# A change to a kernel

A Trainium2 kernel in Tile. Each change is traced through the code before it is run; then its result is given, and at the end why.

## The inputs

From the reference program:

~~~python
D_MODEL = 1024
BATCH = 1
SEQ = 2048
DEPTH = 1
DEC_BATCH = 8
DEC_SEQ = 8
PAST_LEN = 2048
PAGE_SIZE = 128
HEAD_DIM = 64
MIX_WIDTH = D_MODEL
A_W = MIX_WIDTH // 2
B_W = MIX_WIDTH - A_W
H_ATTN = A_W // HEAD_DIM
H_RWKV = B_W // HEAD_DIM
BRANCHES = ((128, 1), (512, 4), (2048, 16))
MAX_WINDOW = 2048
MAX_DIL = 16
Q_BLOCK = 128
NUM_BUCKETS = 32
MAX_DISTANCE = 2048
LORA_W = 64
LORA_A = 64
LORA_G = 160
N_SHIFT = 3 * B_W + LORA_W + LORA_A + LORA_G
N_IN = 3 * A_W + N_SHIFT
D_FF = 4 * D_MODEL
RMS_EPS = 1e-6
GN_EPS = 64e-5
NEG_INF = -1e30
kernel_name = 'hybrid_dilated_attn_rwkv7_step'
f32 = jnp.float32
_drawn_inputs = setup_inputs
def setup_inputs(seed: int = 0) -> dict:
    key = jax.random.key(seed)
    ks = jax.random.split(key, 32)
    L = DEPTH
    lw = min(MAX_WINDOW, PAST_LEN)
    nrm = lambda kk, shape, s: jax.random.normal(kk, shape, f32) * s
    return {
        'x_prompt': nrm(ks[0], (BATCH, SEQ, D_MODEL), 1.0),
        'x_sample': nrm(ks[1], (DEC_BATCH, DEC_SEQ, D_MODEL), 1.0),
        'cache_k_win': nrm(ks[2], (L, DEC_BATCH, lw, H_ATTN, HEAD_DIM), 1.0),
        'cache_v_win': nrm(ks[3], (L, DEC_BATCH, lw, H_ATTN, HEAD_DIM), 1.0),
        'state_wkv': nrm(ks[4], (L, DEC_BATCH, H_RWKV, HEAD_DIM, HEAD_DIM), 0.3),
        'state_shift': nrm(ks[5], (L, DEC_BATCH, N_SHIFT), 1.0),
        'bias_table': nrm(ks[6], (NUM_BUCKETS, H_ATTN), 0.5),
        'ln1_g': 1.0 + nrm(ks[7], (L, D_MODEL), 0.02),
        'w_in': nrm(ks[8], (L, D_MODEL, N_IN), D_MODEL ** -0.5),
        'q_norm_g': 1.0 + nrm(ks[9], (L, HEAD_DIM), 0.02),
        'k_norm_g': 1.0 + nrm(ks[10], (L, HEAD_DIM), 0.02),
        'mu_shift': jax.random.uniform(ks[11], (L, N_SHIFT), f32),
        'w0': jax.random.uniform(ks[12], (L, B_W), f32, -6.0, 1.0),
        'w_lora2': nrm(ks[13], (L, LORA_W, B_W), 0.1),
        'a0': nrm(ks[14], (L, B_W), 0.5),
        'a_lora2': nrm(ks[15], (L, LORA_A, B_W), 0.1),
        'g_lora2': nrm(ks[16], (L, LORA_G, B_W), LORA_G ** -0.5),
        'k_k': 0.85 + nrm(ks[17], (L, B_W), 0.05),
        'k_a': 1.0 + nrm(ks[18], (L, B_W), 0.05),
        'r_k': nrm(ks[19], (L, H_RWKV, HEAD_DIM), 0.1),
        'lnx_g': 1.0 + nrm(ks[20], (L, B_W), 0.02),
        'lnx_b': nrm(ks[21], (L, B_W), 0.02),
        'w_out': nrm(ks[22], (L, D_MODEL, D_MODEL), D_MODEL ** -0.5),
        'ln2_g': 1.0 + nrm(ks[23], (L, D_MODEL), 0.02),
        'w_mlp1': nrm(ks[24], (L, D_MODEL, D_FF), D_MODEL ** -0.5),
        'w_mlp2': nrm(ks[25], (L, D_FF, D_MODEL), D_FF ** -0.5),
    }
def setup_inputs(seed=0):
    import zlib
    import numpy as np
    out = dict(_drawn_inputs(seed))
    spreads = {}
    factors = {'q_norm_g': 154.715,
     'lnx_g': 21.77,
     'lnx_b': 23.059,
     'ln2_g': 9.632,
     'bias_table': 7.164,
     'r_k': 5.125}
    for name, (base, spread) in spreads.items():
        noise = np.random.default_rng([zlib.crc32(name.encode()), seed]).standard_normal(out[name].shape)
        drawn = base * np.exp(spread * noise) if base else spread * noise
        out[name] = __import__('jax').numpy.asarray(drawn.astype(out[name].dtype))
    for name, factor in factors.items():
        out[name] = (out[name] * factor).astype(out[name].dtype)
    return out
~~~

## The kernel

This version passes the check below. Parts that the changes do not touch are left out, as marked.

~~~python
from contextlib import ExitStack
import math
import numpy as np
import concourse.bass as bass
import concourse.tile as tile
from concourse import mybir
F32 = mybir.dt.float32
F32R = mybir.dt.float32r
AF = mybir.ActivationFunctionType
ALU = mybir.AluOpType
AX = mybir.AxisListType
PSUM = bass.MemoryType.PSUM
DRAM = bass.MemoryType.DRAM
P = 128
D = 1024
KT = D // P
T = 2048
NS = 64
NG = 4
GT = 512
UT = 256
C = 32
DECAY = math.exp(-0.5)
NEG = -1e30
def bc(ap, axis, n):
    a = ap.unsqueeze(axis)
    shape = list(a.shape)
    shape[axis] = n
    return a.broadcast_to(shape)
def host_inputs(inp):
# ... lines 31 to 47 left out
    def fm(a, n):
        z = np.zeros(n * P, np.float32)
        z[:a.size] = np.asarray(a).ravel()
        return f(z.reshape(n, P).T)
# ... lines 52 to 55 left out
    out["qkg"] = f(np.stack([np.tile(inp["q_norm_g"][0], 2), np.tile(inp["k_norm_g"][0], 2)], 1))
    out["lw"] = f(inp["w_lora2"][0])
    out["la"] = f(inp["a_lora2"][0])
    out["lg"] = f(inp["g_lora2"][0])
    ss = np.zeros((15 * P, 8), np.float32)
    ss[:1824] = inp["state_shift"][0].T
    out["shift0"] = f(ss.reshape(15, P, 8).transpose(1, 0, 2))
    s0 = inp["state_wkv"][0].transpose(3, 0, 1, 2).reshape(64, 8, 4, 2, 64)
    out["wkv0"] = f(s0.transpose(3, 0, 1, 2, 4).reshape(P, 8, 4, 64))
    out["ident"] = np.eye(P, dtype=np.float32)
    ii = np.arange(P)
    out["blk1"] = f((ii[:, None] // 64) == (ii[None, :] // 64))
    out["sel2"] = f((ii[:, None] // 64) == np.arange(2)[None, :])
    s = np.arange(64)[:, None] % 32
    t = np.arange(64)[None, :]
    m = np.where(t < 32, s < t, s <= t - 32)
    out["cmask"] = f(np.concatenate([m, m], 0))
    out["eye2"] = f(np.concatenate([np.eye(64), np.eye(64)], 0))
    tab = np.concatenate([np.asarray(inp["bias_table"]), np.ones((1, 8))], 0)
    out["btab"] = f(tab)
    out["oneh"] = _onehot()
    sl = np.zeros((16, 4, P), np.float32)
    for ty in range(2):
# ... lines 79 to 83 left out
    for g in range(4):
        for ty in range(2):
            for c in range(4):
                d2[:, g, ty, 4 * ty + c] = pp[:, 0] // 8 == 4 * g + c
    out["mcon"] = f(np.concatenate([pp // 32 == np.arange(4), pp % 32 == np.arange(32), pp % 8 == np.arange(8), d2.reshape(P, 256)], 1))
    out["wsel"] = sl
    kc, vc = inp["cache_k_win"][0], inp["cache_v_win"][0]
# ... lines 91 to 99 left out
def _bucket(dist):
    dist = np.maximum(dist, 0)
    large = 16 + (np.log(np.maximum(dist, 1) / 16) / math.log(2048 / 16) * 16).astype(np.int32)
    return np.where(dist < 16, dist, np.minimum(large, 31)).astype(np.int32)
BRANCH = ((128, 1), (512, 4), (2048, 16))
def _onehot():
    z = np.zeros((33, 3, 384), np.float32)
    for b, (w, d) in enumerate(BRANCH):
        for x in range(384):
            j = 255 - x
            if 0 <= j <= 128:
                z[_bucket(np.array(j * d)), b, x] = 1
            else:
                z[32, b, x] = NEG
    return z
def _sample_onehot():
    z = np.zeros((33, 3 * 528 + 1544), np.float32)
    def put(col, dist, d):
        j = dist // d
        if dist % d == 0 and 0 <= j <= 128:
            z[_bucket(np.array(dist)), col] = 1
        else:
            z[32, col] = NEG
# ... lines 123 to 128 left out
OUTS = {
# ... lines 130 to 138 left out
def build(tc, I, O, dbg=None, upto=9):
    nc = tc.nc
    ctx = ExitStack()
    with ctx:
        _build(ctx, tc, nc, I, O, dbg or {}, upto)
def _build(ctx, tc, nc, I, O, dbg, upto):
    V, S, PE, G = nc.vector, nc.scalar, nc.tensor, nc.gpsimd
    def stt(out, in0, scalar, in1, op0, op1):
        V.scalar_tensor_tensor(out=out, in0=in0, scalar=scalar, in1=in1, op0=op0, op1=op1)
    def tsc(out, in0, s1, s2, op0, op1):
        V.tensor_scalar(out, in0, s1, s2, op0, op1)
    def tt(out, a, b, op):
        V.tensor_tensor(out, a, b, op)
    def act(out, in_, func, bias=0.0, scale=1.0, **kw):
        S.activation(out, in_, func, bias=bias, scale=scale, **kw)
    def pool(**kw):
        if kw.get("space") is not DRAM:
            kw["reuse_waits"] = "tile"
        return tc.tile_pool(**kw)
    const = ctx.enter_context(pool(name="const", bufs=1))
    dram = ctx.enter_context(pool(name="dram", bufs=1, space=DRAM))
    dat = ctx.enter_context(pool(name="dat", bufs=2, space=DRAM))
    ident = const.tile([P, P], F32, name="ident")
    nc.sync.dma_start(out=ident, in_=I["ident"])
    ones = const.tile([P, P], F32, name="ones")
    G.memset(ones, 1.0)
    mhalf = const.tile([P, 32], F32, name="mhalf")
    G.memset(mhalf, -0.5)
    ph1 = ExitStack()
    c1 = ph1.enter_context(pool(name="c1", bufs=1))
    def cload(name, shape=None, eng=nc.sync):
        t = c1.tile(list(I[name].shape) if shape is None else shape, F32, name="c_" + name)
        eng.dma_start(out=t, in_=I[name])
        return t
    blk1 = cload("blk1")
    ln1 = cload("ln1")
    mu = cload("mu")
    pv = const.tile(list(I["pv"].shape), F32, name="c_pv")
    nc.sync.dma_start(out=pv, in_=I["pv"])
    qkg = cload("qkg")
    sel2 = cload("sel2")
    cmask = cload("cmask")
    rmask = c1.tile([P, 256], mybir.dt.bfloat16, name="rmask")
    G.memset(rmask, 1.0)
    G.memset(rmask[:, 0:256:C], 0.0)
    mu1 = c1.tile([P, 15], F32, name="mu1")
    tsc(mu1, mu, -1.0, 1.0, ALU.mult, ALU.add)
    w0h = c1.tile([P, 4], F32, name="w0h")
    tsc(w0h, pv[:, 0, :], 0.5, None, ALU.mult, ALU.bypass)
    a0h = c1.tile([P, 4], F32, name="a0h")
    tsc(a0h, pv[:, 1, :], 0.5, None, ALU.mult, ALU.bypass)
    hkk = c1.tile([P, 4], F32, name="hkk")
    tsc(hkk, pv[:, 2, :], 0.5, None, ALU.mult, ALU.bypass)
    nkk = c1.tile([P, 4], F32, name="nkk")
    tsc(nkk, pv[:, 2, :], -1.0, None, ALU.mult, ALU.bypass)
    hka = c1.tile([P, 4], F32, name="hka")
    tsc(hka, pv[:, 3, :], 0.5, None, ALU.mult, ALU.bypass)
    oka = c1.tile([P, 4], F32, name="oka")
    tsc(oka, pv[:, 3, :], -0.5, 1.0, ALU.mult, ALU.add)
    kkv, rkv_, lxg, lxb = pv[:, 2, :], pv[:, 4, :], pv[:, 5, :], pv[:, 6, :]
    gq = c1.tile([P, 1], F32, name="gq")
    tsc(gq, qkg[:, 0:1], 0.125, None, ALU.mult, ALU.bypass)
    gk = qkg[:, 1:2]
    shift0 = cload("shift0")
    sho = c1.tile([P, 15, 9], F32, name="sho")
    V.memset(sho, 0.0)
    carry = sho[:, :, 8]
    lws = c1.tile([P, 512], F32R, name="lws")
    las = c1.tile([P, 512], F32R, name="las")
    lwl = c1.tile([P, 512], F32R, name="lwl")
    lgh = c1.tile([P, 512], F32R, name="lgh")
    lgl = c1.tile([P, 512], F32R, name="lgl")
    lgt = c1.tile([96, 512], F32R, name="lgt")
    with pool(name="lt", bufs=1) as lt:
        a = lt.tile([P, 512], F32, name="lwa")
        nc.sync.dma_start(out=a[0:64], in_=I["lw"])
        nc.sync.dma_start(out=a[64:128], in_=I["la"])
        act(lws[0:64], a[0:64], AF.Copy)
        act(lws[64:128], a[0:64], AF.Copy)
        act(las[64:128], a[64:128], AF.Copy)
        act(las[0:64], a[64:128], AF.Copy)
        tt(lwl[0:64], a[0:64], lws[0:64].bitcast(F32), ALU.subtract)
        tt(lwl[64:128], a[64:128], las[64:128].bitcast(F32), ALU.subtract)
        b = lt.tile([P, 512], F32, name="lgb")
        nc.sync.dma_start(out=b, in_=I["lg"][0:128])
        act(lgh, b, AF.Copy)
        tt(lgl, b, lgh.bitcast(F32), ALU.subtract)
        b2 = lt.tile([32, 512], F32, name="lgb2")
        nc.sync.dma_start(out=b2, in_=I["lg"][128:160])
        act(lgt[0:32], b2, AF.Copy)
        act(lgt[32:64], b2, AF.Copy)
        tt(lgt[64:96], b2, lgt[0:32].bitcast(F32), ALU.subtract)
    qhD = dram.tile([4, P, T], F32, name="qhD")
    qlD = dram.tile([4, P, T], F32, name="qlD")
    khD = dram.tile([4, P, T], F32, name="khD")
    klD = dram.tile([4, P, T], F32, name="klD")
    vD = dram.tile([T, 512], F32, name="vD")
    vSD = dram.tile([NS, 512], F32, name="vSD")
    qSD = dram.tile([4, P, NS], F32, name="qSD")
    kSD = dram.tile([4, P, NS], F32, name="kSD")
    xsD = dram.tile([15, P, T + NS], F32, name="xsD")
    mixA = dram.tile([4, P, T + NS], F32, name="mixA")
    mixR = dram.tile([4, P, T + NS], F32, name="mixR")
    rw = ph1.enter_context(pool(name="rw", bufs=1))
    rw2 = ph1.enter_context(pool(name="rw2", bufs=2))
    rw3 = ph1.enter_context(pool(name="rw3", bufs=2))
    drw = ph1.enter_context(pool(name="drw", bufs=2, space=DRAM))
    pms = ph1.enter_context(pool(name="pms", bufs=2, space=PSUM))
    pch = ph1.enter_context(pool(name="pch", bufs=1, space=PSUM))
    ppj = ph1.enter_context(pool(name="ppj", bufs=3, space=PSUM, side="right"))
    prj = ExitStack()
    nt = prj.enter_context(pool(name="nt", bufs=1, side="right"))
    wp = prj.enter_context(pool(name="wp", bufs=2, side="right"))
    NZ = 3
    ND = 4
    zt = [rw.tile([P, 2, 4, 64], F32, name=f"z{i}") for i in range(NZ)]
    for z in zt:
        G.memset(z, 0.0)
    dt_ = [rw.tile([P, 2, 4, 64], F32, name=f"d{i}") for i in range(ND)]
    for d in dt_:
        for p in range(4):
            nc.sync.dma_start(out=d[0:64, 0, p, :], in_=I["eye2"][0:64])
            nc.sync.dma_start(out=d[64:128, 1, p, :], in_=I["eye2"][64:128])
    tz_ = [rw.tile([P, 2, 4, 4, C], F32, name=f"tz{i}") for i in range(2)]
    for z in tz_:
        G.memset(z, 0.0)
    def ms():
        return pms.tile([P, 512], F32, name="ms", tag="ms")
    def cs_():
        return pch.tile([P, 512], F32, name="cs", tag="cs")
    def pj():
        return ppj.tile([P, 512], F32, name="pj", tag="pj")
    def split(src, hi, lo):
        act(hi, src, AF.Copy)
        tt(lo, src, hi.bitcast(F32), ALU.subtract)
    def norm1(g):
        n = GT + NS if g == 0 else GT
        ntile = 5 if g == 0 else 4
        ssq2 = rw2.tile([P, 2, 5], F32, name="ssq")
        V.memset(ssq2, 1.0)
        ssq = ssq2
        for i in range(ntile):
            m, r0 = (P, g * GT + i * P) if i < 4 else (NS, T)
            for hf in range(2):
                xt = wp.tile([P, 512], F32, name="xt", tag="qn", bufs=3)
                nc.sync.dma_start(out=xt[:m], in_=I["xtok"][r0:r0 + m, hf * 512:hf * 512 + 512])
                act(xt[:m], xt[:m], AF.Square, accum_out=ssq[:m, hf, i:i + 1])
        ssq = ssq2[:, 0]
        tt(ssq, ssq, ssq2[:, 1], ALU.add)
        tsc(ssq, ssq, 1.0 / D, 1e-6, ALU.mult, ALU.add)
        rst = rw2.tile([P, 5], F32, name="rst")
        G.tensor_tensor(rst, ssq, mhalf[:, 0:5], ALU.pow)
        rb = [pj(), pj()] if g == 0 else [pj()]
        for i in range(ntile):
            m = P if i < 4 else NS
            dg = rw2.tile([P, P], F32, name="dg")
            tsc(dg[:m, :m], ident[:m, :m], rst[:m, i:i + 1], None, ALU.mult, ALU.bypass)
            PE.matmul(rb[i // 4][:, (i % 4) * P:(i % 4) * P + m], ones[:m], dg[:m, :m], start=True, stop=True)
        nh = nt.tile([P, KT, GT + NS], F32R, name="nh")
        nl = nt.tile([P, KT, GT + NS], F32R, name="nl")
        for k in range(KT):
            xg = wp.tile([P, GT + NS], F32, name="xg", tag="xg", bufs=3)
            nc.sync.dma_start(out=xg[:, :n], in_=I[f"xg{g}"][:, k])
            for b in range(len(rb)):
                c0, c1 = b * 512, min(n, b * 512 + 512)
                stt(xg[:, c0:c1], xg[:, c0:c1], ln1[:, k:k + 1], rb[b][:, :c1 - c0], ALU.mult, ALU.mult)
            split(xg[:, :n], nh[:, k, :n], nl[:, k, :n])
        return nh, nl
    def wpanel(src, m):
        sh = list(src.shape)
        wr = wp.tile(sh, F32, name="wr", tag="wr")
        nc.sync.dma_start(out=wr, in_=src)
        wh = wp.tile(sh, F32R, name="wh", tag="wh", bufs=5)
        wl = wp.tile(sh, F32R, name="wl", tag="wl", bufs=5)
        split(wr[:, :, :m], wh[:, :, :m], wl[:, :, :m])
        return wh, wl
    def rproj(g, j, nh, nl):
        m = 32 if j == 14 else P
        chunks = [(0, 288), (288, 288)] if g == 0 else [(0, 512)]
        pss_ = [pj() for _ in chunks]
        for h in range(2):
            wh, wl = wpanel(I["wr"][j, :, 4 * h:4 * h + 4], m)
            for ps, (c0, n) in zip(pss_, chunks):
                i = 0
                for k in range(4):
                    for a, b in ((wh, nh), (wh, nl), (wl, nh)):
                        PE.matmul(ps[:m, :n], a[:, k, :m], b[:, h * 4 + k, c0:c0 + n], start=(h == 0 and i == 0), stop=(h == 1 and i == 11))
                        i += 1
        dst = wp.tile([P, GT + NS], F32, name="xst", tag="xg", bufs=3)
        for ps, (c0, n) in zip(pss_, chunks):
            np_ = min(c0 + n, GT) - c0
            act(dst[:m, c0:c0 + np_], ps[:m, :np_], AF.Copy, scale=mu1[:m, j:j + 1])
            stt(dst[:m, c0 + 1:c0 + np_], ps[:m, :np_ - 1], mu[:m, j:j + 1], dst[:m, c0 + 1:c0 + np_], ALU.mult, ALU.add)
            stt(dst[:m, c0:c0 + 1], carry[:m, j:j + 1], mu[:m, j:j + 1], dst[:m, c0:c0 + 1], ALU.mult, ALU.add)
            act(carry[:m, j:j + 1], ps[:m, np_ - 1:np_], AF.Copy)
            if c0 + n > GT:
                pss = ps[:m, np_:n].rearrange("p (b i) -> p b i", i=8)
                xo = dst[:m, GT:].rearrange("p (b i) -> p b i", i=8)
                act(xo, pss, AF.Copy, scale=mu1[:m, j:j + 1])
                stt(xo[:, :, 1:8], pss[:, :, 0:7], mu[:m, j:j + 1], xo[:, :, 1:8], ALU.mult, ALU.add)
                stt(xo[:, :, 0], shift0[:m, j, :], mu[:m, j:j + 1], xo[:, :, 0], ALU.mult, ALU.add)
                act(sho[:m, j, 0:8], pss[:, :, 7], AF.Copy)
        nc.sync.dma_start(out=xsD[j, :m, g * GT:(g + 1) * GT], in_=dst[:m, :GT])
        if g == 0:
            nc.sync.dma_start(out=xsD[j, :m, T:], in_=dst[:m, GT:])
    def lora_prep(xl, n):
        th = rw.tile([P, UT], F32, name="th", tag="t0")
        act(th[0:64, :n], xl[0:64, :n], AF.Tanh)
        sw = rw.tile([P, UT], F32R, name="sw")
        act(sw[0:64, :n], th[0:64, :n], AF.Copy)
        tt(sw[64:128, :n], th[0:64, :n], sw[0:64, :n].bitcast(F32), ALU.subtract)
        sa = rw.tile([P, UT], F32R, name="sa")
        act(sa[64:128, :n], xl[64:128, :n], AF.Copy)
        tt(sa[0:64, :n], xl[64:128, :n], sa[64:128, :n].bitcast(F32), ALU.subtract)
        return sw, sa
    def gate_prep(gt, x1, x2, n):
        sgh = rw.tile([P, UT], F32R, name="sgh", tag="t1")
        sgl = rw.tile([P, UT], F32R, name="sgl", tag="t2")
        sgt = rw.tile([96, UT], F32R, name="sgt", tag="t3")
        t = rw.tile([P, UT], F32, name="gt", tag="t0")
# ... lines 359 to 361 left out
        t2 = rw.tile([P, UT], F32, name="gt2", tag="t0")
# ... lines 363 to 375 left out
    def prep(st, p, n, r, k, v, sample):
# ... lines 377 to 384 left out
        t0 = rw.tile([P, UT], F32, name="t0", tag="t0")
# ... lines 386 to 390 left out
        Gm = rw.tile([P, 8, C + 1], F32, name="Gm", tag="Gm")
        G.memset(Gm[:, :nch, 0:1], 1.0)
        act(Gm[:, :nch, 1:], c3(t0[:, :n]), AF.Exp, scale=-DECAY)
        t1 = rw.tile([P, UT], F32, name="t1", tag="t1")
# ... lines 395 to 399 left out
        t2 = rw.tile([P, UT], F32, name="t2", tag="t2")
        act(t2[:, :n], za[:, :n], AF.Tanh, bias=a0h[:, p:p + 1], scale=0.5)
        t3 = rw.tile([P, UT], F32, name="t3", tag="t3")
# ... lines 403 to 407 left out
        for ty, rr in ((0, slice(0, 64)), (1, slice(64, 128))):
# ... lines 409 to 428 left out
        vs = rw.tile([P, 2, P], F32, name="vs", bufs=2)
        act(vs[:, :n // P, :].rearrange("p i f -> p (i f)"), vt[:, :n], AF.Copy)
        nc.sync.dma_start(out=vsc[0:n].rearrange("(i q) f -> q i f", q=P)[:, :, ps_], in_=vs[:, :n // P, :])
    bvD = dram.tile([8, P, 3, 384], F32, name="bvD")
    NSV = 3 * 528 + 1544
    svD = dram.tile([8, 8, NSV], F32, name="svD")
    def bias_vectors():
        btab = c1.tile([33, 8], F32, name="btab")
        nc.sync.dma_start(out=btab, in_=I["btab"])
        bv1 = dram.tile([8, 3, 384], F32, name="bv1")
        def by_distance(src, n):
            oh = wp.tile([P, 512], F32, name="oh", tag="qn", bufs=3)
            nc.sync.dma_start(out=oh[:33, :n], in_=src)
            ps = pj()
            PE.matmul(ps[:8, :n], btab, oh[:33, :n], start=True, stop=True)
            sb = wp.tile([P, 512], F32, name="sb", tag="qn", bufs=3)
            act(sb[:8, :n], ps[:8, :n], AF.Copy)
            return sb
        for b in range(3):
            nc.sync.dma_start(out=bv1[:, b], in_=by_distance(I["oneh"][:, b], 384)[:8, :384])
        for h in range(8):
            nc.sync.dma_start(out=bvD[h].rearrange("p b n -> p (b n)"), in_=bc(bv1[h].rearrange("b n -> (b n)"), 0, P))
        for c in range(0, NSV, 512):
            n = min(512, NSV - c)
            sb = by_distance(I["soneh"][:, c:c + n], n)
            for i in range(8):
                nc.sync.dma_start(out=svD[:, i, c:c + n], in_=sb[:8, :n])
    def new_unit():
        return dict(
            L1=rw2.tile([P, 2, 4, 8, 64], F32, name="L1"),
            BK=rw2.tile([P, 4, 8, 64], F32, name="BK"),
            GC=rw2.tile([P, 4, 8], F32, name="GC"),
            qP=rw2.tile([P, 16], F32, name="qP"),
            b1=rw2.tile([P, 4, UT], F32, name="b1"),
            gt=rw2.tile([P, 4, UT], F32, name="gt"),
            vsc=drw.tile([UT, 512], F32, name="vsc"),
        )
    def core(st, n, sample, g, fill):
# ... lines 467 to 472 left out
        qts = rw2.tile([16, P], F32, name="qts")
        act(qts[:2 * nch], qt[:2 * nch, :P], AF.Copy)
        qd = drw.tile([16, P], F32, name="qd")
        nc.sync.dma_start(out=qd[:2 * nch], in_=qts[:2 * nch])
        qv = rw2.tile([P, C], F32, name="qv")
        nc.sync.dma_start(out=qv[:np_], in_=qd[:2 * nch].rearrange("a (p s) -> (a p) s", s=C))
        mtd = drw.tile([2, nch, 4, C, C], F32, name=f"mtd{nch}")
# ... lines 480 to 493 left out
        mt = rw.tile([P, C, C], F32, name="mt", tag="mt")
        nc.sync.dma_start(out=mt[:np_], in_=mtd.rearrange("y c p s t -> (y c p) s t"))
        for ty, r0 in ((0, 64), (1, 0)):
            G.memset(L1[r0:r0 + C, ty, :, :nch, :C], 0.0)
        def dprep(c, ci):
            tp = cs_()
            tpv = tp.rearrange("p (a f) -> p a f", a=4)
            for p in range(4):
                PE.transpose(tpv[:, p, :], BK[:, p, c:c + 2, :].rearrange("p c t -> p (c t)"), ident)
            de, do = dt_[ci % ND], dt_[(ci + 1) % ND]
            act(de[64:128, 0], tpv[0:64, :, 0:64], AF.Copy)
            act(de[0:64, 1], tpv[0:64, :, 64:128], AF.Copy)
            act(do[64:128, 0], tpv[64:128, :, 0:64], AF.Copy)
            act(do[0:64, 1], tpv[64:128, :, 64:128], AF.Copy)
        def vload(c, ci):
            z = zt[ci % NZ]
            vv = vsc[c * C:(c + 1) * C].rearrange("t (p f) -> t p f", p=4)
            nc.sync.dma_start(out=z[96:128, 0], in_=vv[:, :, 0:64])
            nc.sync.dma_start(out=z[32:64, 1], in_=vv[:, :, 64:128])
            if sample:
                nc.sync.dma_start(out=z[0:64, 0], in_=I["wkv0"][0:64, c])
                nc.sync.dma_start(out=z[64:128, 1], in_=I["wkv0"][64:128, c])
# ... lines 516 to 521 left out
        xt = mt
        tmp = rw.tile([P, 256], F32, name="itmp")
        L = 8 if sample else C
# ... lines 525 to 531 left out
        xtd = drw.tile([2, nch, 4, C, C], F32, name=f"xtd{nch}")
        nc.sync.dma_start(out=xtd.rearrange("y c p s t -> (y c p) s t"), in_=xt[:np_])
        def tload(c, ci):
            tz = tz_[(ci // 4) % 2]
            for p in range(4):
                for ty in range(2):
                    nc.sync.dma_start(out=tz[32 * p:32 * p + 32, ty, p], in_=xtd[ty, c:c + 4, p].rearrange("c s t -> s c t"))
        tload(0, ci0)
        fill(7)
        def norm(c, yps):
            y8 = yps.rearrange("p c t f -> p (c t) f")
            mean = rw2.tile([P, 8], F32, name="mean")
            V.tensor_reduce(mean, y8, AX.X, ALU.add)
            tsc(mean, mean, 1.0 / 64, None, ALU.mult, ALU.bypass)
            yc = rw.tile([P, 8, 64], F32, name="yc", tag="w", bufs=3)
            tt(yc, y8, bc(mean, 2, 64), ALU.subtract)
            yield
            ysq = rw.tile([P, 8, 64], F32, name="ysq", tag="w", bufs=3)
            act(ysq, yc, AF.Square)
            yield
            var = rw2.tile([P, 8], F32, name="var")
            V.tensor_reduce(var, ysq, AX.X, ALU.add)
            tsc(var, var, 1.0 / 64, 64e-5, ALU.mult, ALU.add)
            rs = rw2.tile([P, 8], F32, name="rs")
# ... lines 556 to 564 left out
            mo = rw.tile([P, 4, P], F32, name="mo", tag="w", bufs=3)
# ... lines 566 to 582 left out
        def slot(n):
            for it in pend[:1]:
                if next(it, 0) == 0:
                    pend.remove(it)
            fill(n)
        yps = None
        for c in range(nch):
# ... lines 590 to 592 left out
            pu = pch.tile([P, 512], F32, name="pu")
# ... lines 594 to 599 left out
            pq = rw2.tile([P, 2, 64], F32, name="pq")
# ... lines 601 to 613 left out
            if sample:
                so = rw.tile([P, 4, 64], F32, name="so", tag="w", bufs=3)
# ... lines 616 to 623 left out
            if c % 4 == 0:
                yps = pch.tile([P, 4, 2, 64], F32, name="yps")
# ... lines 626 to 628 left out
            if c + 2 < nch:
                vload(c + 2, ci + 2)
            if c % 4 == 2 and c + 2 < nch:
                tload(c + 2, ci + 2)
            if c % 4 == 3:
# ... lines 634 to 638 left out
    def proj(g):
        nh, nl = norm1(g)
        for j in (12, 13, 14, 4, 0, 8, 5, 1, 9, 6, 2, 10, 7, 3, 11):
            rproj(g, j, nh, nl)
        return nh, nl
    def unit(g):
        st = new_unit()
        def load(j, tag):
            t = rw3.tile([P, UT], F32, name=tag, tag=tag)
            m = 32 if j == 14 else P
            nc.sync.dma_start(out=t[:m], in_=xsD[j, :m, g * UT:(g + 1) * UT])
            return t
        st["lora"] = lora_prep(load(12, "xr"), UT)
        x1, x2 = load(13, "xk"), load(14, "xv")
        gate_prep(st["gt"], x1, x2[:32], UT)
        for p in range(4):
            k, r, v = load(4 + p, "xk"), load(p, "xr"), load(8 + p, "xv")
            prep(st, p, UT, r, k, v, False)
        return st
    def sample_unit():
        st = new_unit()
        pad = lambda ap: ap.rearrange("p (b i) -> p b i", i=C)[:, :, :8]
        cmp_ = lambda ap: ap.rearrange("p (b i) -> p b i", i=8)
        def padded(j, tag):
            c = rw3.tile([P, NS], F32, name="xsc", bufs=2)
            nc.sync.dma_start(out=c, in_=xsD[j, :, T:])
            t = rw3.tile([P, UT], F32, name=tag, tag=tag)
            G.memset(t, 0.0)
            G.tensor_copy(pad(t), cmp_(c))
            return t
        st["lora"] = lora_prep(padded(12, "xr"), 256)
        x1 = rw3.tile([P, UT], F32, name="xk", tag="xk")
        nc.sync.dma_start(out=x1[:, :NS], in_=xsD[13, :, T:])
        nc.sync.dma_start(out=x1[:32, NS:2 * NS], in_=xsD[14, :32, T:])
        gate_prep(st["gt"], x1[:, :NS], x1[:32, NS:2 * NS], NS)
        for p in range(4):
            k, r, v = padded(4 + p, "xk"), padded(p, "xr"), padded(8 + p, "xv")
            prep(st, p, 256, r, k, v, True)
        return st
    def qkv(g, nh, nl):
        ntile = 5 if g == 0 else 4
        for cp in range(6):
# ... lines 681 to 694 left out
            if cp >= 4:
                for i in range(ntile):
                    m = P if i < 4 else NS
                    vo = wp.tile([P, 256], F32, name="vo", tag="vo")
# ... lines 699 to 709 left out
            ss = wp.tile([P, 5, 4], F32, name="qss")
            qn = []
            for i in range(0, ntile, 2):
                t = wp.tile([P, 2, 256], F32, name="qn", tag="qn", bufs=3)
# ... lines 714 to 719 left out
            for i in range(0, ntile, 2):
                m, w = (P, 2) if i < 4 else (NS, 1)
                sq = wp.tile([P, 2, 256], F32, name="qsq", tag="xg", bufs=3)
# ... lines 723 to 725 left out
            rs = wp.tile([P, 5, 4], F32, name="qrs")
# ... lines 727 to 730 left out
            for pp in range(2):
# ... lines 732 to 736 left out
                hi = wp.tile([P, 512], F32R, name="qhi", tag="xg", bufs=3)
                act(hi, tp, AF.Copy, scale=gg)
                lo = wp.tile([P, 512], F32R, name="qlo", tag="xg", bufs=3)
# ... lines 740 to 743 left out
                if not isq:
                    ko = wp.tile([P, 512], F32, name="ko", tag="xg", bufs=3)
                    act(ko, tp, AF.Copy, scale=gg)
                    nc.sync.dma_start(out=O["o_kT"][p, :, g * GT:(g + 1) * GT], in_=ko)
            if g == 0:
# ... lines 749 to 751 left out
                for pp in range(2):
                    PE.transpose(t2[:, pp * NS:(pp + 1) * NS], qn[2][:NS, 0, pp * P:(pp + 1) * P], ident[:NS, :NS])
                qs_ = wp.tile([P, 2, NS], F32, name="qks", tag="vo")
                act(qs_.rearrange("p a t -> p (a t)"), t2[:, :2 * NS], AF.Copy, scale=gg)
# ... lines 756 to 759 left out
    def pump(it):
        def fill(n):
            for _ in range(n):
                next(it, None)
        return fill
    nhl = proj(0)
# ... lines 766 to 770 left out
    for g in range(NG):
        for u in (2 * g, 2 * g + 1):
            core(unit(u), UT, False, u, lambda n: None)
        qkv(g, *nhl)
        if g + 1 < NG:
            nhl = proj(g + 1)
            if g + 2 == NG:
                nc.sync.dma_start(out=O["o_shift"], in_=sho)
    prj.close()
    ph1.close()
    ph2 = ExitStack()
    kq = ph2.enter_context(pool(name="kq", bufs=9, side="right"))
    ar = ph2.enter_context(pool(name="ar", bufs=1, side="right"))
    ae = ph2.enter_context(pool(name="ae", bufs=1))
    at = ph2.enter_context(pool(name="at", bufs=1))
    sat = ph2.enter_context(pool(name="sat", bufs=1))
    ppo = ph2.enter_context(pool(name="ppo", bufs=1, space=PSUM, side="right"))
    psc = ph2.enter_context(pool(name="psc", bufs=3, space=PSUM, side="right"))
    ppt = ph2.enter_context(pool(name="ppt", bufs=2, space=PSUM))
    pax = ph2.enter_context(pool(name="pax", bufs=2, space=PSUM))
    def cols(ap, b, i, both):
        if b == 0:
            return ap[:, (i - both) * P:(i + 1) * P]
        if b == 1:
            g, q = i // 4, i % 4
            return ap[:, (g - both) * 512 + q:(g + 1) * 512:4]
        return ap[:, i:T:16]
    def evac(dst, src):
        evac.n += 1
        if evac.n % 2 == 0:
            act(dst, src, AF.Copy)
        else:
            V.tensor_copy(dst, src)
    evac.n = 0
    def kq_load(p):
        klo = kq.tile([P, T], F32R, name="klo", tag="kq")
        K = []
        for ty in range(2):
            rr = slice(ty * 64, ty * 64 + 64)
            kst = kq.tile([P, T], F32R, name=f"kst{ty}", tag="kq")
            qst = kq.tile([P, T], F32R, name=f"qst{ty}", tag="kq")
# ... lines 812 to 817 left out
    def bias_load(p, b):
        bts = []
        for ty in range(2):
            bt = ae.tile([P, 256], F32, name=f"bt{b}{ty}")
            nc.sync.dma_start(out=bt, in_=bass.AP(tensor=bvD.tensor, offset=bvD.offset + (2 * p + ty) * P * 1152 + b * 384 + 127, ap=[[1151, P], [1, 256]]))
            bts.append(bt)
        return bts
    def v_loads():
        for p in range(4):
            fs = slice(p * P, (p + 1) * P)
            for b in range(3):
                sv = vD.rearrange(("(i m) f -> m i f", "(g m q) f -> m g q f", "(m r) f -> m r f")[b], **({"m": P}, {"m": P, "q": 4}, {"r": 16})[b])
                for grp in range(4):
                    vt = ar.tile([P, 4, P], F32, name="vt", bufs=4)
                    nc.sync.dma_start(out=vt, in_=sv[:, grp, :, fs] if b == 1 else sv[:, grp * 4:grp * 4 + 4, fs])
                    yield vt
    vgen = v_loads()
    vq = []
    def next_v():
        while len(vq) < 3:
            v = next(vgen, None)
            if v is None:
                break
            vq.append(v)
        return vq.pop(0)
    def attention(p, pump, ahead):
        K, klo = ahead.pop(("kq", p))
        st = at.tile([P, 2, 3, 4, 2, 4], F32, name="st", bufs=2)
        ob = [at.tile([P, T], F32, name=f"ob{b}", bufs=2 if b == 0 else 1) for b in range(3)]
        for b in range(3):
# ... lines 848 to 854 left out
            for grp in range(4):
                vp, vt = vt, next_v()
                o = ppo.tile([P, 512], F32, name="o")
                for t2 in range(0, 4, 2 if b < 2 else 4):
# ... lines 859 to 861 left out
                    for ty in range(2):
                        kst, qst = K[ty]
                        rr = slice(ty * 64, ty * 64 + 64)
                        ps = psc.tile([P, 512], F32, name="sc")
                        e = ae.tile([P, 512], F32, name="e", bufs=4)
# ... lines 867 to 885 left out
                    for e, blocks in work:
                        pt = ppt.tile([P, 512], F32, name="pt")
                        pts = at.tile([P, 512], F32, name="pts", bufs=4)
# ... lines 889 to 907 left out
    def merge(p, ob, st):
        for ty in range(2):
# ... lines 910 to 913 left out
        sw = at.tile([P, 6, P], F32, name="sw")
        ps = pax.tile([P, 512], F32, name="ax", tag="ax")
# ... lines 916 to 927 left out
        ps = pax.tile([P, 512], F32, name="ax", tag="ax")
# ... lines 929 to 933 left out
        def nat(x, b):
            v = sw[:, 2 * b + x]
            return v if b == 0 else v.rearrange("c (q n) -> c n q", q=(0, 4, 16)[b])
        def alike(ap, b):
            return ap if b == 0 else ap.rearrange("c (n q) -> c n q", q=(0, 4, 16)[b])
        nall = at.tile([P, P], F32, name="nall")
# ... lines 940 to 942 left out
        sc = at.tile([P, 3, P], F32, name="scw")
# ... lines 944 to 947 left out
        dn = at.tile([P, P], F32, name="dn")
        dm = at.tile([P, P], F32, name="dm")
# ... lines 950 to 957 left out
        wh = at.tile([P, 2, 3, P], F32R, name="wh2", tag="sw")
        act(wh[:, 0], sc, AF.Copy)
        tt(wh[:, 1], sc, wh[:, 0].bitcast(F32), ALU.subtract)
        wD = dat.tile([6, 4, 8, P], F32, name="wD")
        for g in range(4):
            nc.sync.dma_start(out=wD[:, g].rearrange("a r n -> r a n"), in_=wh[32 * g:32 * g + 8].rearrange("p x b n -> p (x b) n").bitcast(F32))
        wr = at.tile([16, 3, 512], F32R, name="wrow")
# ... lines 965 to 968 left out
        for g in range(4):
            cs = slice(g * 512, (g + 1) * 512)
            for b in range(3):
                ps = pax.tile([P, 512], F32, name="ax", tag="ax")
# ... lines 973 to 982 left out
    wsel = at.tile([16, 4, P], F32R, name="wsel")
    wsel0 = at.tile([16, 4, P], F32, name="wsel0", tag="pts", bufs=4)
    nc.sync.dma_start(out=wsel0, in_=I["wsel"])
    act(wsel, wsel0, AF.Copy)
    mcon = at.tile([P, 300], F32, name="mcon")
# ... lines 988 to 990 left out
    zst = at.tile([P, 2, 4, 4, 32], F32, name="zst")
    G.memset(zst, 0.0)
    mv2 = at.tile([P, 2, 2, 4, 4, 8], F32, name="mv2")
    sbias = sat.tile([P, 136 + 520 + 1288], F32, name="sbias")
# ... lines 995 to 997 left out
        r0 = 32 * (h // 2) + 8 * (h % 2)
# ... lines 999 to 1004 left out
    qSs = sat.tile([P, 4, NS], F32, name="qSs", tag="pts", bufs=2)
    nc.sync.dma_start(out=qSs, in_=qSD.rearrange("h p t -> p h t"))
    kSs = sat.tile([P, 4, NS], F32, name="kSs")
    nc.sync.dma_start(out=kSs, in_=kSD.rearrange("h p t -> p h t"))
    qbd = sat.tile([P, 8, 4, 32], F32, name="qbd")
    G.memset(qbd, 0.0)
    for ty in range(2):
        rr = slice(ty * 64, ty * 64 + 64)
        for p in range(4):
            G.tensor_copy(qbd[rr, :, p, ty * 8:ty * 8 + 8], qSs[rr, p].rearrange("p (b i) -> p b i", i=8))
    attS = sat.tile([P, 4, NS], F32, name="attS")
    def sample_attention(b):
        pr = sat.tile([P, 136 + 520 + 1288], F32, name="pr")
        p1, p4, p16 = pr[:, 0:136], pr[:, 136:656], pr[:, 656:]
        nm = sat.tile([P, 3], F32, name="snm", bufs=2)
        dn = sat.tile([P, 3], F32, name="sdn", bufs=2)
# ... lines 1021 to 1027 left out
        for k0, n, parts in runs:
            ps = psc.tile([P, 512], F32, name="sc")
            for p in range(4):
                kt = sat.tile([P, 512], F32, name="kt", bufs=4)
# ... lines 1032 to 1042 left out
        al = sat.tile([P, 1], F32, name="sal", bufs=2)
        V.tensor_reduce(al, nm, AX.X, ALU.min)
        w = sat.tile([P, 3], F32, name="sw3", bufs=2)
# ... lines 1046 to 1055 left out
        o = pax.tile([P, 512], F32, name="ax", tag="ax")
        blocks = [(i * P, P, i) for i in range(4)] + [(520 + i * P, P, 4 + i) for i in range(6)] + [(512, 8, None)]
        for q0 in range(0, 11, 4):
            bl = blocks[q0:q0 + 4]
            pt = ppt.tile([P, 512], F32, name="pt")
            pts = sat.tile([P, 512], F32, name="pts", bufs=2)
# ... lines 1062 to 1069 left out
            for y, (c0, n, kb) in enumerate(bl):
                if kb is None:
                    vt = sat.tile([P, 512], F32, name="vSs", tag="vtS", bufs=3)[:8]
                    nc.sync.dma_start(out=vt, in_=vSD[b * 8:b * 8 + 8])
                else:
                    vt = sat.tile([P, 512], F32, name="vtS", bufs=3)
# ... lines 1076 to 1079 left out
        os_ = sat.tile([P, P], F32, name="os")
        act(os_, o[:, :P], AF.Copy)
        yield
        tp = ppt.tile([P, 512], F32, name="pt")
        PE.transpose(tp[:, :P], os_, ident)
        for ty in range(2):
# ... lines 1086 to 1088 left out
    def late(n):
        for _ in range(n):
            yield
    def chain(*its):
        for it in its:
            yield from it
# ... lines 1095 to 1097 left out
        def pump():
            for it, n in zip(streams, (2, 2)):
                for _ in range(n):
                    next(it, None)
# ... lines 1102 to 1114 left out
    NT = T + NS
# ... lines 1116 to 1119 left out
    h = hp.tile([P, KT, NT], F32, name="h")
    ln2 = hp.tile([P, KT], F32, name="ln2")
    nc.sync.dma_start(out=ln2, in_=I["ln2"])
    ssq = [hp.tile([P, 9], F32, name=f"ssq{i}") for i in range(2)]
    rst = [hp.tile([P, 9], F32, name=f"rst{i}") for i in range(2)]
    for t in ssq:
        V.memset(t, 1.0)
    def mpanel(src):
        wr = mw.tile([P, 4, P], F32, name="wr", tag="wr", bufs=4)
        nc.sync.dma_start(out=wr, in_=src)
        wh = mw.tile([P, 4, P], F32R, name="wh", tag="wh", bufs=4)
        wl = mw.tile([P, 4, P], F32R, name="wl", tag="wl", bufs=4)
        split(wr, wh, wl)
        return wh, wl
    def square_sums(i, ps):
        c0 = i * P if i < 9 else 1088 + (i - 9) * P
        m = NS if i == 8 else P
        sa = mw.tile([P, 4, P], F32, name="sq", tag="mt2")
        sb = mw.tile([P, 4, P], F32, name="sq", tag="mt2")
# ... lines 1139 to 1149 left out
    with pool(name="wo", bufs=1) as wo, pool(name="wo2", bufs=2) as wo2, pool(name="pwo", bufs=5, space=PSUM) as pwo, pool(name="pst", bufs=1, space=PSUM) as pst:
        woh = wo.tile([P, KT, D], F32R, name="woh")
        wol = wo.tile([P, KT, D], F32R, name="wol")
        order = (4, 5, 6, 7, 0, 1, 2, 3)
        for k in order:
            for o in range(0, D, 512):
                wr = wo2.tile([P, 512], F32, name="wor", bufs=3)
# ... lines 1157 to 1161 left out
        for n in (424, 422, 422, 422, 422):
            mh = wo2.tile([P, KT, 424], F32R, name="mh", bufs=1)
            ml = wo2.tile([P, KT, 424], F32R, name="ml", bufs=1)
            for k in order:
                src = (mixA if k < 4 else mixR)[k % 4]
                mr = wo2.tile([P, 424], F32, name="mr", bufs=3)
# ... lines 1168 to 1173 left out
            for o in range(KT):
                xt = wo2.tile([P, 424], F32, name="xr3")
                nc.sync.dma_start(out=xt[:, :n], in_=I["xh"][:, o, c0:c0 + n])
                ps = pwo.tile([P, 512], F32, name="pwo")
# ... lines 1178 to 1184 left out
            while tile_ < 17 and ends[tile_] <= c0 < NT:
                square_sums(tile_, pst.tile([P, 512], F32, name="pst"))
                tile_ += 1
    with pool(name="mm", bufs=1) as mm, pool(name="pm1", bufs=4, space=PSUM) as pm1, pool(name="pm2", bufs=4, space=PSUM) as pm2:
        def normed(half):
            base, ns = halves[half]
            nh_ = sum(ns)
            mh = mm.tile([P, KT, 1088], F32R, name="mmh")
            ml = mm.tile([P, KT, 1088], F32R, name="mml")
            nb = (nh_ + P - 1) // P
            step = 3 if half == 0 else 4
            for i0 in range(0, nb, step):
                rb = pm1.tile([P, 512], F32, name="pm1")
                n = 0
                for i in range(i0, min(nb, i0 + step)):
                    m = min(P, nh_ - i * P)
                    dg = mw.tile([P, P], F32, name="dg2")
# ... lines 1202 to 1204 left out
                for k in range(KT):
                    t = mw.tile([P, 512], F32, name="mt2")
# ... lines 1207 to 1211 left out
        while tile_ < 17:
            square_sums(tile_, pm2.tile([P, 512], F32, name="pm2"))
            tile_ += 1
        for half, (base, ns) in enumerate(halves):
            mh, ml = nxt
            offs = [sum(ns[:i]) for i in range(len(ns))]
            for fc in range(8):
                hs = []
                for f in range(4):
                    fh = mm.tile([P, 1088], F32R, name="fh", bufs=4)
                    fl = mm.tile([P, 1088], F32R, name="fl", bufs=4)
                    pss = [pm1.tile([P, 512], F32, name="pm1") for _ in ns]
# ... lines 1224 to 1231 left out
                    for ps, c0, n in zip(pss, offs, ns):
                        r = mw.tile([P, 512], F32, name="rl", tag="rl")
# ... lines 1234 to 1239 left out
                for o in range(KT):
                    wh, wl = mpanel(I["w2"][fc, o])
                    for c0, n in zip(offs, ns):
                        ps = pm2.tile([P, 512], F32, name="pm2")
# ... lines 1244 to 1253 left out
def kernel(**inputs):
    import concourse.bacc as bacc
    from concourse.bass_utils import run_bass_kernel_spmd
    host = host_inputs({k: np.asarray(v) for k, v in inputs.items()})
    nc = bacc.Bacc("TRN2", target_bir_lowering=False, num_devices=1)
    I = {n: nc.dram_tensor("in_" + n, a.shape, mybir.dt.from_np(a.dtype), kind="ExternalInput").ap() for n, a in host.items()}
    O = {n: nc.dram_tensor("out_" + n, sh, F32, kind="ExternalOutput").ap() for n, sh in OUTS.items()}
    with tile.TileContext(nc, schedule_with_timeline_sim=True) as tc:
        build(tc, I, O)
    r = run_bass_kernel_spmd(nc, [{"in_" + n: a for n, a in host.items()}], core_ids=[0])
    return outputs({n: np.asarray(r.results[0]["out_" + n]) for n in OUTS})
# ... lines 1265 to 1280 left out
        f(np.stack([wkv(a) for a in o["o_wkvs"]])[None]),
# ... lines 1282 to 1284 left out
~~~

## The check

Each version is built for the chip and then run in the instruction-level simulator with its race detector on. The run must end, and the outputs must be finite and agree with the reference within bounds. A version can fail by a data race, a semaphore race, a deadlock, NaN or inf, wrong values, a read of memory that it has not written, or a refusal by the build. The simulator fills memory that was never written with NaN and refuses most reads of bytes that still belong to an earlier tile. Tile gives a tile its slot at its first write; tiles of one tag take their slots in the order in which the code first writes them, while other ready work may be reordered; a deadlock over slots is found when the kernel is built.

## Change 1, to the kernel above

~~~diff
--- before.py
+++ after.py
@@ -70,7 +70,6 @@
     t = np.arange(64)[None, :]
     m = np.where(t < 32, s < t, s <= t - 32)
     out["cmask"] = f(np.concatenate([m, m], 0))
-    out["eye2"] = f(np.concatenate([np.eye(64), np.eye(64)], 0))
     tab = np.concatenate([np.asarray(inp["bias_table"]), np.ones((1, 8))], 0)
     out["btab"] = f(tab)
     out["oneh"] = _onehot()
@@ -159,75 +158,17 @@
     dram = ctx.enter_context(pool(name="dram", bufs=1, space=DRAM))
     dat = ctx.enter_context(pool(name="dat", bufs=2, space=DRAM))
     ident = const.tile([P, P], F32, name="ident")
-    nc.sync.dma_start(out=ident, in_=I["ident"])
     ones = const.tile([P, P], F32, name="ones")
     G.memset(ones, 1.0)
     mhalf = const.tile([P, 32], F32, name="mhalf")
     G.memset(mhalf, -0.5)
     ph1 = ExitStack()
     c1 = ph1.enter_context(pool(name="c1", bufs=1))
+    ln1 = c1.tile([P, KT], F32, name="ln1")
     def cload(name, shape=None, eng=nc.sync):
         t = c1.tile(list(I[name].shape) if shape is None else shape, F32, name="c_" + name)
         eng.dma_start(out=t, in_=I[name])
         return t
-    blk1 = cload("blk1")
-    ln1 = cload("ln1")
-    mu = cload("mu")
-    pv = const.tile(list(I["pv"].shape), F32, name="c_pv")
-    nc.sync.dma_start(out=pv, in_=I["pv"])
-    qkg = cload("qkg")
-    sel2 = cload("sel2")
-    cmask = cload("cmask")
-    rmask = c1.tile([P, 256], mybir.dt.bfloat16, name="rmask")
-    G.memset(rmask, 1.0)
-    G.memset(rmask[:, 0:256:C], 0.0)
-    mu1 = c1.tile([P, 15], F32, name="mu1")
-    tsc(mu1, mu, -1.0, 1.0, ALU.mult, ALU.add)
-    w0h = c1.tile([P, 4], F32, name="w0h")
-    tsc(w0h, pv[:, 0, :], 0.5, None, ALU.mult, ALU.bypass)
-    a0h = c1.tile([P, 4], F32, name="a0h")
-    tsc(a0h, pv[:, 1, :], 0.5, None, ALU.mult, ALU.bypass)
-    hkk = c1.tile([P, 4], F32, name="hkk")
-    tsc(hkk, pv[:, 2, :], 0.5, None, ALU.mult, ALU.bypass)
-    nkk = c1.tile([P, 4], F32, name="nkk")
-    tsc(nkk, pv[:, 2, :], -1.0, None, ALU.mult, ALU.bypass)
-    hka = c1.tile([P, 4], F32, name="hka")
-    tsc(hka, pv[:, 3, :], 0.5, None, ALU.mult, ALU.bypass)
-    oka = c1.tile([P, 4], F32, name="oka")
-    tsc(oka, pv[:, 3, :], -0.5, 1.0, ALU.mult, ALU.add)
-    kkv, rkv_, lxg, lxb = pv[:, 2, :], pv[:, 4, :], pv[:, 5, :], pv[:, 6, :]
-    gq = c1.tile([P, 1], F32, name="gq")
-    tsc(gq, qkg[:, 0:1], 0.125, None, ALU.mult, ALU.bypass)
-    gk = qkg[:, 1:2]
-    shift0 = cload("shift0")
-    sho = c1.tile([P, 15, 9], F32, name="sho")
-    V.memset(sho, 0.0)
-    carry = sho[:, :, 8]
-    lws = c1.tile([P, 512], F32R, name="lws")
-    las = c1.tile([P, 512], F32R, name="las")
-    lwl = c1.tile([P, 512], F32R, name="lwl")
-    lgh = c1.tile([P, 512], F32R, name="lgh")
-    lgl = c1.tile([P, 512], F32R, name="lgl")
-    lgt = c1.tile([96, 512], F32R, name="lgt")
-    with pool(name="lt", bufs=1) as lt:
-        a = lt.tile([P, 512], F32, name="lwa")
-        nc.sync.dma_start(out=a[0:64], in_=I["lw"])
-        nc.sync.dma_start(out=a[64:128], in_=I["la"])
-        act(lws[0:64], a[0:64], AF.Copy)
-        act(lws[64:128], a[0:64], AF.Copy)
-        act(las[64:128], a[64:128], AF.Copy)
-        act(las[0:64], a[64:128], AF.Copy)
-        tt(lwl[0:64], a[0:64], lws[0:64].bitcast(F32), ALU.subtract)
-        tt(lwl[64:128], a[64:128], las[64:128].bitcast(F32), ALU.subtract)
-        b = lt.tile([P, 512], F32, name="lgb")
-        nc.sync.dma_start(out=b, in_=I["lg"][0:128])
-        act(lgh, b, AF.Copy)
-        tt(lgl, b, lgh.bitcast(F32), ALU.subtract)
-        b2 = lt.tile([32, 512], F32, name="lgb2")
-        nc.sync.dma_start(out=b2, in_=I["lg"][128:160])
-        act(lgt[0:32], b2, AF.Copy)
-        act(lgt[32:64], b2, AF.Copy)
-        tt(lgt[64:96], b2, lgt[0:32].bitcast(F32), ALU.subtract)
     qhD = dram.tile([4, P, T], F32, name="qhD")
     qlD = dram.tile([4, P, T], F32, name="qlD")
     khD = dram.tile([4, P, T], F32, name="khD")
@@ -255,10 +196,6 @@
     for z in zt:
         G.memset(z, 0.0)
     dt_ = [rw.tile([P, 2, 4, 64], F32, name=f"d{i}") for i in range(ND)]
-    for d in dt_:
-        for p in range(4):
-            nc.sync.dma_start(out=d[0:64, 0, p, :], in_=I["eye2"][0:64])
-            nc.sync.dma_start(out=d[64:128, 1, p, :], in_=I["eye2"][64:128])
     tz_ = [rw.tile([P, 2, 4, 4, C], F32, name=f"tz{i}") for i in range(2)]
     for z in tz_:
         G.memset(z, 0.0)
@@ -277,8 +214,16 @@
         ssq2 = rw2.tile([P, 2, 5], F32, name="ssq")
         V.memset(ssq2, 1.0)
         ssq = ssq2
+        if g == 0:
+            xb = nt.tile([P, KT, GT + NS], F32, name="xb", tag="nl").rearrange("p k t -> p (k t)")
         for i in range(ntile):
             m, r0 = (P, g * GT + i * P) if i < 4 else (NS, T)
+            if g == 0 and i < 4:
+                xt = xb[:, i * D:(i + 1) * D]
+                nc.sync.dma_start(out=xt, in_=I["xtok"][r0:r0 + m])
+                act(xt, xt, AF.Square, accum_out=ssq[:, 0, i:i + 1])
+                V.memset(ssq[:, 1, i:i + 1], 0.0)
+                continue
             for hf in range(2):
                 xt = wp.tile([P, 512], F32, name="xt", tag="qn", bufs=3)
                 nc.sync.dma_start(out=xt[:m], in_=I["xtok"][r0:r0 + m, hf * 512:hf * 512 + 512])
@@ -286,6 +231,9 @@
         ssq = ssq2[:, 0]
         tt(ssq, ssq, ssq2[:, 1], ALU.add)
         tsc(ssq, ssq, 1.0 / D, 1e-6, ALU.mult, ALU.add)
+        if g == 0:
+            nc.sync.dma_start(out=ln1, in_=I["ln1"])
+            nc.sync.dma_start(out=ident, in_=I["ident"])
         rst = rw2.tile([P, 5], F32, name="rst")
         G.tensor_tensor(rst, ssq, mhalf[:, 0:5], ALU.pow)
         rb = [pj(), pj()] if g == 0 else [pj()]
@@ -636,8 +584,7 @@
         while pend:
             slot(1)
     core.count = 0
-    def proj(g):
-        nh, nl = norm1(g)
+    def proj(g, nh, nl):
         for j in (12, 13, 14, 4, 0, 8, 5, 1, 9, 6, 2, 10, 7, 3, 11):
             rproj(g, j, nh, nl)
         return nh, nl
@@ -762,7 +709,68 @@
             for _ in range(n):
                 next(it, None)
         return fill
-    nhl = proj(0)
+    nhl = norm1(0)
+    mu = cload("mu")
+    shift0 = cload("shift0")
+    mu1 = c1.tile([P, 15], F32, name="mu1")
+    tsc(mu1, mu, -1.0, 1.0, ALU.mult, ALU.add)
+    sho = c1.tile([P, 15, 9], F32, name="sho")
+    V.memset(sho, 0.0)
+    carry = sho[:, :, 8]
+    pv = const.tile(list(I["pv"].shape), F32, name="c_pv")
+    nc.sync.dma_start(out=pv, in_=I["pv"])
+    qkg = cload("qkg")
+    blk1 = cload("blk1")
+    sel2 = cload("sel2")
+    cmask = cload("cmask")
+    rmask = c1.tile([P, 256], mybir.dt.bfloat16, name="rmask")
+    G.memset(rmask, 1.0)
+    G.memset(rmask[:, 0:256:C], 0.0)
+    w0h = c1.tile([P, 4], F32, name="w0h")
+    tsc(w0h, pv[:, 0, :], 0.5, None, ALU.mult, ALU.bypass)
+    a0h = c1.tile([P, 4], F32, name="a0h")
+    tsc(a0h, pv[:, 1, :], 0.5, None, ALU.mult, ALU.bypass)
+    hkk = c1.tile([P, 4], F32, name="hkk")
+    tsc(hkk, pv[:, 2, :], 0.5, None, ALU.mult, ALU.bypass)
+    nkk = c1.tile([P, 4], F32, name="nkk")
+    tsc(nkk, pv[:, 2, :], -1.0, None, ALU.mult, ALU.bypass)
+    hka = c1.tile([P, 4], F32, name="hka")
+    tsc(hka, pv[:, 3, :], 0.5, None, ALU.mult, ALU.bypass)
+    oka = c1.tile([P, 4], F32, name="oka")
+    tsc(oka, pv[:, 3, :], -0.5, 1.0, ALU.mult, ALU.add)
+    kkv, rkv_, lxg, lxb = pv[:, 2, :], pv[:, 4, :], pv[:, 5, :], pv[:, 6, :]
+    gq = c1.tile([P, 1], F32, name="gq")
+    tsc(gq, qkg[:, 0:1], 0.125, None, ALU.mult, ALU.bypass)
+    gk = qkg[:, 1:2]
+    lws = c1.tile([P, 512], F32R, name="lws")
+    las = c1.tile([P, 512], F32R, name="las")
+    lwl = c1.tile([P, 512], F32R, name="lwl")
+    lgh = c1.tile([P, 512], F32R, name="lgh")
+    lgl = c1.tile([P, 512], F32R, name="lgl")
+    lgt = c1.tile([96, 512], F32R, name="lgt")
+    a_ = wp.tile([P, 512], F32, name="lwa", tag="qn", bufs=3)
+    nc.sync.dma_start(out=a_[0:64], in_=I["lw"])
+    nc.sync.dma_start(out=a_[64:128], in_=I["la"])
+    act(lws[0:64], a_[0:64], AF.Copy)
+    act(lws[64:128], a_[0:64], AF.Copy)
+    act(las[64:128], a_[64:128], AF.Copy)
+    act(las[0:64], a_[64:128], AF.Copy)
+    tt(lwl[0:64], a_[0:64], lws[0:64].bitcast(F32), ALU.subtract)
+    tt(lwl[64:128], a_[64:128], las[64:128].bitcast(F32), ALU.subtract)
+    b_ = wp.tile([P, 512], F32, name="lgb", tag="qn", bufs=3)
+    nc.sync.dma_start(out=b_, in_=I["lg"][0:128])
+    act(lgh, b_, AF.Copy)
+    tt(lgl, b_, lgh.bitcast(F32), ALU.subtract)
+    b2 = wp.tile([P, 512], F32, name="lgb2", tag="qn", bufs=3)[:32]
+    nc.sync.dma_start(out=b2, in_=I["lg"][128:160])
+    act(lgt[0:32], b2, AF.Copy)
+    act(lgt[32:64], b2, AF.Copy)
+    tt(lgt[64:96], b2, lgt[0:32].bitcast(F32), ALU.subtract)
+    for d in dt_:
+        for ty in range(2):
+            rr = slice(ty * 64, ty * 64 + 64)
+            G.tensor_copy(d[rr, ty], bc(ident[rr, rr], 1, 4))
+    proj(0, *nhl)
     bias_vectors()
     core(sample_unit(), UT, True, -1, lambda n: None)
     z = zt[core.count % NZ]
@@ -773,7 +781,7 @@
             core(unit(u), UT, False, u, lambda n: None)
         qkv(g, *nhl)
         if g + 1 < NG:
-            nhl = proj(g + 1)
+            nhl = proj(g + 1, *norm1(g + 1))
             if g + 2 == NG:
                 nc.sync.dma_start(out=O["o_shift"], in_=sho)
     prj.close()
~~~

### Trace

1. The hunks, in order.
 - `host_inputs`: the `eye2` array goes.
 - Setup: `ident`'s DMA, all the constant loads, the `lt` pool and its splits go. `ln1 = c1.tile([P, KT], ...)` is only declared.
 - `dt_`: the eight `eye2` DMAs per tile go.
 - `norm1`: for `g == 0` a tile `xb` under tag `nl` takes the first four token tiles. The DMAs of `ln1` and `ident` follow the sums.
 - `proj` takes `nh, nl` as arguments.
 - Before `proj(0, *nhl)`: `norm1(0)`, the constants, the LoRA splits through tag `qn`, and `G.tensor_copy` of `ident` blocks into `dt_`.
 - Later groups: `proj(g + 1, *norm1(g + 1))`.

2. `eye2`. Its printed readers were the two DMAs per `p` in the `dt_` loop, and both are removed. `kernel` builds `I` from whatever `host_inputs` returns, so the missing key costs nothing. Parts of `host_inputs` are left out.

3. Does anything read `ident` or `ln1` before their DMAs?
 - `ident` is read in `norm1` by `tsc(dg[:m, :m], ident[:m, :m], ...)`, which follows `nc.sync.dma_start(out=ident, in_=I["ident"])` in program order. Tile turns that read-after-write into a semaphore wait.
 - `ln1` is read by the `stt` over `xg`, later still.
 - Both DMAs sit under `g == 0`, and `norm1(0)` is the first call of all. Groups 1 to 3, the transposes in `core` and `qkv`, and phase 2 come after it.
 - Shape of `ln1`: the tile is [128, 8] and the reads are `ln1[:, k:k + 1]` for k up to 7. The host line that packs it is left out. The old tile took the array's own shape under the same reads, and `ln2` is loaded into a [P, KT] tile too.

4. Bounds of `xb`. The tile is [128, 8, 576], flattened to [128, 4608].
 - i = 0 takes columns 0 to 1024, i = 1 takes 1024 to 2048, and i = 3 ends at 4096, which is under 4608.
 - The source `I["xtok"][r0:r0 + m]` has rows 0 to 128 on the first trip and 384 to 512 on the last. The half loads index columns 0 to 1024, so the row is D wide and the shapes agree.
 - i = 4 has m = 64 and r0 = 2048. It falls through to the old two half loads.

5. Are the sums the same?
 - `V.memset(ssq2, 1.0)` comes first. For i < 4 the accumulator output goes to `ssq[:, 0, i:i + 1]` over 1024 elements, and `V.memset(ssq[:, 1, i:i + 1], 0.0)` clears the other half.
 - `tt(ssq, ssq, ssq2[:, 1], ALU.add)` then gives the full sum plus 0, where it gave the sum of two halves. For i = 4 the halves fill [:64, 0:2, 4], and rows 64 to 127 hold 1 + 1 = 2, finite and unused because `dg` takes `[:m]`.
 - At this point the name `ssq` still means `ssq2`; the rebinding to `ssq2[:, 0]` follows the loop. Without the zero memset a stale 1.0 would be added; the line is present.

6. The shared slot: can `nl` overwrite `xb` early, or block for ever?
 - `nt` has `bufs=1`, so tag `nl` has one slot of 8 × 576 × 4 = 18432 bytes, the same for both tiles. The `nl` tile has no explicit tag, and the code elsewhere relies on the name being the tag (`name="vSs", tag="vtS"` beside `name="vtS"`).
 - `xb` is first written by the four `xtok` DMAs and last touched by the fourth `Square`. `nl` is first written by `tt(lo, ...)` in `split` for k = 0, which needs `rb`, hence `rst`, hence every sum from `xb`. The order required by the slot is the order of the data, so there is no cycle.
 - The release covers every accessor of `xb`: four DMAs and four in-place activations.
 - F32 and F32R in one tag already occur in `t1` (`sgh` and `t1`). Matmuls read `nl` only through its own F32R writes.
 - In group 0 the writes cover all 576 columns; in groups 1 to 3 they cover 512, and `chunks` reads 512.

7. The moved names. `rproj` needs `mu`, `mu1`, `shift0`, `carry` and `sho`; all are bound and written between `norm1(0)` and `proj(0, *nhl)`.
 - `V.memset(sho, 0.0)` precedes the first carry read, so group 0 starts from zero.
 - `blk1`, `sel2`, `cmask`, `rmask`, `gq`, `gk`, `pv` and the slices `kkv` to `lxb` are bound before `core`, `unit` and `qkv` are called. Closures read them at call time.
 - Does `c1` in `norm1` (`c0, c1 = b * 512, ...`) damage the pool name? It is a local of `norm1`; `cload` sees the `_build` variable, which remains the pool.

8. The `qn` tag for the splits. It has three slots of [P, 512] F32, 2048 bytes.
 - First writes in order: the two `xt` halves of i = 4, then `lwa` in the third slot, `lgb` after the first `xt` is squared, `lgb2` after the second. Next `oh` and `sb` in `bias_vectors` wait for the splits to finish reading. Those readers wait only on their own DMAs and, for the `tt` subtractions, on the `act` copies before them, so every slot returns.
 - `lwa` is filled by two DMAs over 0:64 and 64:128. `b2` is the view `[:32]`, written on 32 rows and read on 32. `lgt` rows 0:32, 32:64 and 64:96 are written as before.
 - Space: the `lt` pool vanishes and `qn` does not grow, since it already held [P, 512].

9. `dt_` from `ident`. `ident[rr, rr]` is [64, 64]; `bc(..., 1, 4)` makes [64, 4, 64] with a zero step, and `d[rr, ty]` is [64, 4, 64].
 - ty = 0 writes partitions 0:64 of half 0 with the leading identity block; ty = 1 writes 64:128 of half 1 with columns 64:128, again an identity. That equals the old `eye2` content.
 - Source and destination start on the same partition and both are in SBUF, so GpSimd's lack of PSUM access does not matter. `dprep` writes only the complementary quarters, `[64:128, 0]` and `[0:64, 1]`, of `de` and of `do`.
 - Neighbours on GpSimd are the `rmask` memsets, with disjoint bytes. The wait on `ident`'s DMA comes from Tile's tracking.

10. `proj` and the last groups. `nhl = norm1(0)` survives the ignored return of `proj(0, *nhl)`, so `qkv(0, *nhl)` gets the right panels. For g = 0, 1, 2 `norm1(g + 1)` runs after `qkv(g, *nhl)`, so `nh` and `nl` of the old group have had their readers. `o_shift` is stored after the call with g + 2 = 4, as before.

11. PSUM: in `norm1(0)` `rb` takes two of the three `pj` slots. The moved code between it and `proj` uses no PSUM, so the following `pj` order is unchanged.

12. Weighing. No fault is found on the printed lines. The riskiest new access is `xb` in `nl`'s only slot; the `split` write of `nl`, which needs `rst` from all of `xb`'s sums, closes it. A pass is forecast, with a small remainder for the unseen packing of `ln1`.

Verdict before the run: it passes the check (chance of passing: 90 in 100).

### Result

The version passed the check.

## Why change 1 passed

A near version read memory that it had not written, or went out of bounds:

~~~text
RuntimeError: Attempt to read data for sbuf tensor ident_62 (id: 6) accessed memory that's uninitialized
~~~

From that version to this one:

~~~diff
--- before.py
+++ after.py
@@ -197,8 +197,4 @@
         G.memset(z, 0.0)
     dt_ = [rw.tile([P, 2, 4, 64], F32, name=f"d{i}") for i in range(ND)]
-    for d in dt_:
-        for ty in range(2):
-            rr = slice(ty * 64, ty * 64 + 64)
-            G.tensor_copy(d[rr, ty], bc(ident[rr, rr], 1, 4))
     tz_ = [rw.tile([P, 2, 4, 4, C], F32, name=f"tz{i}") for i in range(2)]
     for z in tz_:
@@ -771,4 +767,8 @@
     act(lgt[32:64], b2, AF.Copy)
     tt(lgt[64:96], b2, lgt[0:32].bitcast(F32), ALU.subtract)
+    for d in dt_:
+        for ty in range(2):
+            rr = slice(ty * 64, ty * 64 + 64)
+            G.tensor_copy(d[rr, ty], bc(ident[rr, rr], 1, 4))
     proj(0, *nhl)
     bias_vectors()
~~~

The rule comes from the check, which can fail a read of memory that the version has not written: what a copy like `G.tensor_copy` reads must be written, in program order, before it. This change moves the only write of `ident`, `nc.sync.dma_start(out=ident, in_=I["ident"])`, from the setup into `norm1` under `if g == 0:`. It also makes `ident` the source of the `dt_` tiles, through `G.tensor_copy(d[rr, ty], bc(ident[rr, rr], 1, 4))`.

In the passing version those copies stand after `nhl = norm1(0)`. The DMA is therefore already recorded when they read `ident`, and Tile orders the read behind it. The scaling `tsc(dg[:m, :m], ident[:m, :m], ...)` likewise follows the DMA inside `norm1`.

The near version had the same copies directly after `dt_` was allocated, before `norm1(0)`. No write of `ident` preceded them, so there was nothing for Tile to make them wait for. The message names `ident_62` as uninitialized, and the lines that differ are exactly those copies. The message does not name the reading instruction, but moving those copies alone removed the fault.

Before the change, the load of `ident` sat in the setup, ahead of every reader. The reuse of `nl`'s one slot by `xb` also holds: the first write of `nl` depends on the sums taken from `xb`.

On a chip. No chip run of this version is shown, and a pass in the simulator leaves that open.

The trace in hindsight. The forecast was right. Step 3 decided it, by asking what reads `ident` before its DMA and answering that `norm1(0)` comes first. Step 9 applied this to the copies, but it rested the order on "Tile's tracking" and did not state that they stand after `nhl = norm1(0)`, which is what the near version lacked. Step 12 ranked the `xb` slot as riskiest instead. The result settles the doubt about the packing of `ln1`, which step 3 left to an unprinted host line, and the doubt about the shared slot of `xb` and `nl`.

To carry over. When a constant's load is moved into a function that runs later, list every reader of that tile, new ones included, and check that each is issued after the load itself, inside the call that now contains it or after that call.
